# A change to a kernel

A Trainium2 kernel in raw Bass. Each change is traced through the code before it is run; then its result is given, and at the end why.

## The inputs

From the reference program:

~~~python
D_MODEL = 1024
BATCH = 1
SEQ = 512
DEPTH = 1
N_META = 16
ATT_HEADS = 4
ATT_HEAD_DIM = 64
ATT_V_DIM = 2 * ATT_HEAD_DIM
REC_HEADS = 4
REC_DK = 128
REC_DV = 128
ATT_WIDTH = ATT_HEADS * ATT_V_DIM
REC_WIDTH = REC_HEADS * REC_DV
MIX_WIDTH = ATT_WIDTH + REC_WIDTH
COL_SIZES = (
    ATT_HEADS * 2 * ATT_HEAD_DIM,
    ATT_HEADS * 2 * ATT_HEAD_DIM,
    ATT_WIDTH,
    REC_HEADS * REC_DK,
    REC_HEADS * REC_DK,
    REC_WIDTH,
    REC_WIDTH,
)
IN_COLS = sum(COL_SIZES)
SPLIT_POINTS = tuple(int(v) for v in np.cumsum(COL_SIZES)[:-1])
Q_BLOCK = 128
REC_CHUNK = 64
ROPE_THETA = 10000.0
PEER_HEADS = 8
PEER_QUERY_DIM = 256
N_KEYS = 128
N_EXPERTS = N_KEYS * N_KEYS
PEER_TOPK = 16
PEER_BLOCK = 128
EPS = 1e-6
EXPAND = 2
D_MIX = EXPAND * D_MODEL
D_SSD = D_MIX // 2
D_MLA = D_MIX - D_SSD
SSD_HEAD_DIM = 64
SSD_HEADS = D_SSD // SSD_HEAD_DIM
SSD_GROUPS = 2
SSD_HPG = SSD_HEADS // SSD_GROUPS
SSD_STATE = 128
CONV_WIDTH = 4
CHUNK = 128
MLA_HEADS = 8
D_FF = 2816
def setup_inputs(seed=0):
    out = dict(first_inputs(seed))
    for name, value in second_inputs(seed + 1).items():
        if name != "x":
            out[name + "_2"] = value
    return out
def setup_inputs(seed=0):
    import zlib
    import numpy as np
    out = dict(_drawn_inputs(seed))
    spreads = {}
    factors = {'rec_norm_w': 3.631,
     'diff_lambda_k2': 6.195,
     'diff_subln_w': 2.832,
     'final_norm_w': 2.75,
     'norm_ffn1_2': 2.745,
     'conv_b_2': 7.426,
     'd_skip_2': 28.158,
     'ssd_norm_w_2': 9.423,
     'q_norm_w_2': 8.0,
     'kv_norm_w_2': 3.312,
     'mla_norm_w_2': 9.015,
     'norm_ffn2_2': 3.38}
    for name, (base, spread) in spreads.items():
        noise = np.random.default_rng([zlib.crc32(name.encode()), seed]).standard_normal(out[name].shape)
        drawn = base * np.exp(spread * noise) if base else spread * noise
        out[name] = __import__('jax').numpy.asarray(drawn.astype(out[name].dtype))
    for name, factor in factors.items():
        out[name] = (out[name] * factor).astype(out[name].dtype)
    return out
~~~

## The kernel

This version passes the check below. Parts that the changes do not touch are left out, as marked.

~~~python
import math
from contextlib import ExitStack
import concourse.bass as bass
import numpy as np
from concourse import mybir
F32 = mybir.dt.float32
F32R = mybir.dt.float32r
U32 = mybir.dt.uint32
I32 = mybir.dt.int32
ALU = mybir.AluOpType
ACT = mybir.ActivationFunctionType
AX = mybir.AxisListType
P = 128
D = 1024
KC = D // P
T = 512
# ... lines 17 to 20 left out
BANK = 512
# ... lines 22 to 24 left out
AH, AHD, AV = 4, 64, 128
RH, RK = 4, 128
SUB = 16
LAM0 = 0.2
PH, TOPK, NK = 8, 16, 128
# ... lines 30 to 32 left out
SH, SHD, SG, SN = 16, 64, 2, 128
HPG = SH // SG
MH, NOPE, ROPE, MV = 8, 64, 32, 128
QKD = NOPE + ROPE
QL, KVL = 384, 256
class Chain:
    def __init__(self, engine, semaphore, start):
        self.engine, self.semaphore, self.count, self.base = engine, semaphore, start, 0
# ... lines 41 to 62 left out
        self.core, self.name, self.handle = core, name, core.sem(name)
        self.base = core.sems[name][1]
    def at(self, n):
        return self.base + n
    def used(self, n):
        self.core.sems[self.name][1] = self.base + n
NAMES = {}
LIMIT = 229344
# ... lines 71 to 73 left out
def sbuf(nc, ctx, name, shape, dtype=F32):
    return ctx.enter_context(nc.sbuf_tensor(numbered(name), shape, dtype))
class Scratch:
    def __init__(self, nc, offset, end=None):
        self.nc, self.offset, self.end = nc, offset, end
    def sbuf(self, name, shape, dtype=F32):
        made = self.nc.alloc_sbuf_tensor_at(numbered(name), shape, dtype, offset=self.offset)
        self.offset += math.prod(shape[1:]) * 4 + 31 & ~31
        assert self.end is None or self.offset <= self.end, (name, self.offset, self.end)
        return made
# ... lines 84 to 86 left out
    def __init__(self, core, ctx, name, shape, scratch=None):
        def own(part):
            return sbuf(core.nc, ctx, part, shape, F32R) if scratch is None else scratch.sbuf(part, shape, F32R)
        self.high = own(f"{name}_high")
        self.low = own(f"{name}_low")
# ... lines 92 to 95 left out
def norm_to_features(core, x, ident, feat, scale, bias=None, meta=None, rstd_out=None, scratch=None, ahead=None):
# ... lines 97 to 99 left out
    with ExitStack() as ctx:
        def own(name, shape):
            return sbuf(nc, ctx, name, shape) if scratch is None else scratch.sbuf(name, shape)
        sq = own("norm_sq", [P, 2, D])
# ... lines 104 to 106 left out
        full = own("norm_full", [P, 4, T])
        banks = [psum(nc, ctx, f"norm_bank{i}", [P, BANK]) for i in range(7)]
        mbank = psum(nc, ctx, "norm_meta", [P, KC * NM])
        ss_clear, sq_done, sq_dve, ms_ready, rstd_ready, diag_ready, turned, whole, high, low = [
# ... lines 111 to 143 left out
        def _(dve):
# ... lines 145 to 154 left out
            dve.wait_ge(sq_dve.handle, sq_dve.at(n_tiles - SUMS_ACT))
            chain.link(dve.tensor_scalar(rstd[:, 0:n_tiles], ss[:, 0:n_tiles], 1.0 / D, EPS, ALU.mult, ALU.add))
            dve.reciprocal(rstd[:, 0:n_tiles], rstd[:, 0:n_tiles]).then_inc(ms_ready.handle, 1)
            dve.wait_ge(rstd_ready.handle, rstd_ready.at(1))
            for t in range(n_tiles):
                last = dve.tensor_scalar(diag[:, t, :], ident[:, :], rstd[:, t:t + 1], None, ALU.mult)
            last.then_inc(diag_ready.handle, 1)
# ... lines 162 to 168 left out
            for f in range(0 if bias is None else KC + 1):
                if f < KC:
# ... lines 171 to 173 left out
                    dve.tensor_scalar(full[:, f % 4, :], banks[f % 7][:, :], scale[:, f:f + 1], bias[:, f:f + 1],
                                      ALU.mult, ALU.add).then_inc(whole.handle, 1)
# ... lines 176 to 191 left out
        def _(pe):
            pe.wait_ge(diag_ready.handle, diag_ready.at(1))
# ... lines 194 to 209 left out
def load_first(core, t, dram):
    nc = core.nc
    with ExitStack() as ctx:
# ... lines 213 to 218 left out
        dots, exps = core.sem("small_dots"), core.sem("small_exps")
# ... lines 220 to 224 left out
        def _(sp):
# ... lines 226 to 230 left out
            sp.dma_start(t.ffn_norm[:, :], dram["ffn_norm_cols"]).then_inc(loaded, 16)
# ... lines 232 to 242 left out
        def _(dve):
            chain = core.chain(dve, "dve_step")
            dve.wait_ge(loaded, 16 * n_loads)
            for n in range(2):
                last = dve.tensor_tensor_reduce(out=lam_junk[:, n, :], in0=lam_in[:, 2 * n, :], in1=lam_in[:, 2 * n + 1, :],
                                                scale=1.0, scalar=0.0, op0=ALU.mult, op1=ALU.add,
# ... lines 249 to 251 left out
            dve.tensor_tensor(lb_in[:, :, :], lb_in[:, :, :], lb_top[:, :].unsqueeze(1).broadcast_to([P, 2, RH]),
                              ALU.subtract).then_inc(dots, 1)
# ... lines 254 to 262 left out
        def _(act):
            act.wait_ge(c_in, 16)
            act.activation(t.c_col[:, :], t.c_col[:, :], ACT.Silu)
            act.wait_ge(dots, 1)
# ... lines 267 to 277 left out
class Weights:
    RAW = 3
    def __init__(self, core, ctx, name, slabs, rooms=None, ring=2):
# ... lines 281 to 288 left out
        self.high, self.low, self.used = [Signal(core, f"{name}_{n}") for n in ("high", "low", "used")]
# ... lines 290 to 308 left out
    def split_low(self, dve, n):
        size = self.taken(self.slabs[n])
        dve.wait_ge(self.high.handle, self.high.at(n + 1))
        dve.tensor_tensor(self.w.low[:, n % self.RING, 0:size], self.raw[:, n % self.RAW, 0:size],
                          self.w.high[:, n % self.RING, 0:size].bitcast(F32), ALU.subtract).then_inc(self.low.handle, 1)
# ... lines 314 to 317 left out
    def high_first(self, act):
        for n in range(self.RING):
            self.split_high(act, n)
    def low_first(self, dve):
        for n in range(self.RING):
            self.split_low(dve, n)
        self.split = self.RING
# ... lines 325 to 334 left out
def project(core, feat, weights, moves, beside=None, beside_dve=None, before_moves=None, beside_act=None, beside_pe=None,
            banks_used=8):
    nc = core.nc
    BANKS = banks_used
    slabs = weights.slabs
    N = len(slabs)
    with ExitStack() as ctx:
        banks = [psum(nc, ctx, f"proj_bank{i}", [P, BANK]) for i in range(BANKS)]
        out_done, moved = [Signal(core, f"proj_{n}") for n in ("out_done", "moved")]
        low, used, taken = weights.low, weights.used, weights.taken
# ... lines 345 to 432 left out
        turned, swung_done = core.sem("rope_turned"), core.sem("rope_swung")
# ... lines 434 to 480 left out
        project(core, feat, weights, moves, beside, beside_dve, beside_pe=beside_pe, banks_used=6)
def first_attention(core, t, dram):
    nc = core.nc
    scale = AHD ** -0.5
# ... lines 485 to 487 left out
    with ExitStack() as ctx:
# ... lines 489 to 498 left out
        scored, max_ready, exp_done, weighed, turned, turned_moved, summed, out_moved = [
            core.sem(f"att_{n}") for n in ("scored", "max", "exp", "weighed", "turned", "turned_moved", "summed", "out_moved")]
# ... lines 501 to 558 left out
        def move_turned(act, u):
# ... lines 560 to 563 left out
            act.activation(w_meta[:, u % 2, :], meta_turned(u), ACT.Copy).then_inc(turned_moved, 1)
            act.activation(w_turned[:, u % 2, 0:i + 1, :], turn_bank[:, 0:i + 1, :], ACT.Copy).then_inc(turned_moved, 1)
        @block.scalar
        def _(act):
            for u in range(N):
                for half in range(2):
                    act.wait_ge(max_ready, 2 * u + (2 if long(u) else half + 1))
                    if u >= 2:
                        act.wait_ge(weighed, u - 1)
                    for c, (src, at, n) in enumerate(pieces(u, half)):
                        last = act.activation(prob[:, u % 2, half, at:at + n], src, ACT.Exp, bias=stat[:, u % 2, half, 1:2],
                                              scale=scale, accum_out=stat[:, u % 2, half, 2 + c:3 + c])
# ... lines 576 to 580 left out
        def _(dve):
            chain = core.chain(dve, "dve_step")
            dve.wait_ge(mask_in, 16)
            def maxima(u):
                for half in range(2):
                    own = stat[:, u % 2, half, :]
                    dve.wait_ge(scored, 2 * u + (2 if long(u) else half + 1))
# ... lines 588 to 595 left out
                    dve.tensor_scalar(own[:, 1:2], own[:, 0:1], -scale, None, ALU.mult).then_inc(max_ready, 1)
# ... lines 597 to 622 left out
def gated_scan(core, t, dram):
    nc = core.nc
    PARTS = ((0, 1), (3, 4), (6, 7))
    GATES = ((2, 0.5), (5, 1.0), (8, 0.5))
# ... lines 627 to 630 left out
    W = RH * RK
    with ExitStack() as ctx:
# ... lines 633 to 644 left out
        keys = sbuf(nc, ctx, "keys_t", [P, 2, W])
# ... lines 646 to 685 left out
        def _(act):
# ... lines 687 to 698 left out
            def move_gate(u):
                act.wait_ge(gates_done, u + 1)
                act.activation(t.gate[:, u // 2, (u % 2) * BANK:(u % 2 + 1) * BANK], gate_bank[u % 2][:, :], ACT.Copy,
                               scale=GATES[u // 2][1]).then_inc(gates_moved, 1)
            def move_keys(m):
# ... lines 704 to 706 left out
                act.activation(keys[0:size(m), m % 2, :], k_bank[0:size(m), :], ACT.Copy).then_inc(k_moved, 1)
# ... lines 708 to 717 left out
            for n in range(TT):
                act.wait_ge(o_summed, n + 1)
                act.activation(t.rec[:, n, :], gate_bank[n % 2][:, :], ACT.Copy).then_inc(o_moved, 1)
        @block.vector
        def _(dve):
# ... lines 723 to 746 left out
            dve.tensor_tensor(real(kd).rearrange("p h (n s) -> p h n s", s=P),
                              tiles[:, :, :, P - 1:P].broadcast_to([P, RH, TT, P]), tiles, ALU.subtract).then_inc(decays, 1)
            def differences(lv):
# ... lines 750 to 754 left out
                dve.tensor_tensor(side(dst, b, True), side(real(cum), b, True), origin, ALU.subtract).then_inc(diffs, 1)
# ... lines 756 to 878 left out
def first_merge(core, t, dram, w_out, half, room, sq, beside):
    nc = core.nc
    W = 2 * P
    END = 54
    with ExitStack() as ctx:
        feat = room.sbuf("mixed_t", [P, KC, W])
        ss = room.sbuf("head_ss", [P, 2, KC])
        banks = [psum(nc, ctx, f"merge_bank{i}", [P, BANK]) for i in range(4)]
        w_loaded, squared, sums, ms_ready, rstd_ready, gates, scaled, turned, moved, out_done = [
# ... lines 888 to 901 left out
        def _(act):
            for i in range(2):
                if i:
                    act.wait_ge(sums.handle, sums.at(1))
                for part in range(2):
                    act.activation(sq[:, part * BANK:(part + 1) * BANK], part_of(i, part), ACT.Square)\
                       .then_inc(squared.handle, 1)
                beside.weights(act, 2 * i + 2)
            act.activation(t.rg[:, 2 * half:2 * half + 2, :], t.rg[:, 2 * half:2 * half + 2, :], ACT.Silu)\
               .then_inc(gates.handle, 1)
            beside.weights(act, 6)
            act.wait_ge(ms_ready.handle, ms_ready.at(1))
            act.activation(ss[:, :, :], ss[:, :, :], ACT.Sqrt).then_inc(rstd_ready.handle, 1)
            beside.weights(act, 14)
            for g in range(4):
                act.wait_ge(turned.handle, turned.at(g + 1))
                for f in (2 * g, 2 * g + 1):
                    act.activation(feat[:, f, :], banks[g][:, (f % 2) * W:(f % 2 + 1) * W], ACT.Copy,
                                   scale=t.mixed_scale[:, f:f + 1]).then_inc(moved.handle, 1)
# ... lines 921 to 923 left out
        def _(dve):
            chain = core.chain(dve, "dve_step")
            for i in range(2):
                dve.wait_ge(squared.handle, squared.at(2 * i + 2))
                dve.tensor_reduce(ss[:, i, :], sq[:, :].rearrange("p (h v) -> p h v", v=P), AX.X, ALU.add)\
                   .then_inc(sums.handle, 1)
                beside.dots(dve, 2 * i + 3)
            dve.wait_ge(sums.handle, sums.at(2))
            chain.link(dve.tensor_scalar(ss[:, :, :], ss[:, :, :], 1.0 / P, EPS, ALU.mult, ALU.add))
            dve.reciprocal(ss[:, :, :], ss[:, :, :]).then_inc(ms_ready.handle, 1)
            beside.dots(dve, 9)
            dve.wait_ge(rstd_ready.handle, rstd_ready.at(1))
            dve.wait_ge(gates.handle, gates.at(1))
            for i in range(2):
                for part in range(2):
# ... lines 939 to 943 left out
                    else:
                        chain.link(last)
                        dve.tensor_tensor(part_of(i, 1), part_of(i, 1), t.rg[:, 2 * half + i, :], ALU.mult)\
                           .then_inc(scaled.handle, 1)
                beside.dots(dve, 10 + i)
            for u in range(4):
                beside.dots(dve, 18 + 8 * (u + 1) + 1)
                tile, c = 2 * half + u // 2, u % 2
                dve.wait_ge(out_done.handle, out_done.at(u + 1))
                x = t.x[:, tile, c * BANK:(c + 1) * BANK]
                dve.tensor_tensor(x, x, banks[u][:, :], ALU.add)
            beside.dots(dve, END)
        @block.tensor
        def _(pe):
            beside.sums(pe, 12)
            pe.wait_ge(scaled.handle, scaled.at(4))
            for g in range(4):
                for f in (2 * g, 2 * g + 1):
                    for i in range(2):
                        src = part_of(i, f // 4)[:, (f % 4) * P:(f % 4 + 1) * P]
                        at = (f % 2) * W + i * P
                        last = pe.transpose(banks[g][:, at:at + P], src, t.ident[:, :])
                last.then_inc(turned.handle, 1)
                beside.sums(pe, 13 + g)
            beside.sums(pe, 18)
            pe.wait_ge(moved.handle, moved.at(KC))
            if half == 0:
                pe.wait_ge(w_loaded.handle, w_loaded.at(32))
            for u in range(4):
                i, c = u // 2, u % 2
                for k in range(KC):
                    last = pe.matmul(banks[u][:, :], feat[:, k, i * P:(i + 1) * P], w_out[:, c, k, :],
                                     start=(k == 0), stop=(k == KC - 1))
                    if k == KC - 1:
                        last.then_inc(out_done.handle, 1)
                    beside.sums(pe, 18 + 8 * u + k + 1)
            beside.sums(pe, END)
        for s, n in ((w_loaded, 32 * (half == 0)), (squared, 4), (sums, 2), (ms_ready, 1), (rstd_ready, 1), (gates, 1),
# ... lines 982 to 1001 stand in the diff
            sp.dma_start(row_w[:, :], dram["ffn_norm_w"].broadcast_to([P, D])).then_inc(row_in.handle, 16)
            weights.load_first(sp)
            sp.dma_start(keys[:, :, :], dram["peer_subkeys"]).then_inc(keys_in.handle, 16)
        @block.gpsimd
        def _(pool):
            beside.gathers(pool, END)
        @block.scalar
        def _(act):
            act.activation(sq[:, 0, :], t.x[:, first, :], ACT.Square, accum_out=ss[:, 0:1]).then_inc(sq_act.handle, 1)
# ... lines 1011 to 1020 stand in the diff
        def _(dve):
            chain = core.chain(dve, "dve_step")
            dve.tensor_tensor_reduce(out=sq[:, 1, :], in0=t.x[:, first + 1, :], in1=t.x[:, first + 1, :], scale=1.0,
                                     scalar=0.0, op0=ALU.mult, op1=ALU.add, accum_out=ss[:, 1:2]).then_inc(sq_dve.handle, 1)
            beside.dots(dve, 2)
            dve.wait_ge(sq_act.handle, sq_act.at(1))
            dve.wait_ge(sq_dve.handle, sq_dve.at(1))
            chain.link(dve.tensor_scalar(ss[:, :], ss[:, :], 1.0 / D, EPS, ALU.mult, ALU.add))
            dve.reciprocal(ss[:, :], ss[:, :]).then_inc(ms_ready.handle, 1)
            beside.dots(dve, 5)
            dve.wait_ge(rstd_ready.handle, rstd_ready.at(1))
# ... lines 1032 to 1057 stand in the diff
            beside.sums(pe, 6)
            pe.wait_ge(diag_ready.handle, diag_ready.at(1))
            for g in range(4):
                for f in (2 * g, 2 * g + 1):
                    for i in range(2):
                        last = pe.matmul(banks[g][:, f % 2, i * P:(i + 1) * P], t.x[:, first + i, f * P:(f + 1) * P],
                                         diag[:, i, :], start=True, stop=True)
                last.then_inc(turned.handle, 1)
# ... lines 1066 to 1072 stand in the diff
    nc = core.nc
    W = 2 * P
    QB, RING, PACE = 2 * PH, weights.RING, 7
    END = PACE * QB + 8
    with ExitStack() as ctx:
        q_bank = [psum(nc, ctx, f"query_bank{i}", [P, BANK]) for i in range(2)]
        s_bank = [psum(nc, ctx, f"score_bank{i}", [P, TT, NK]) for i in range(2)]
        q_moved, s_done, s_moved = [Signal(core, f"query_{n}") for n in ("moved", "scored", "scores_moved")]
        low, q_done = weights.low, weights.used
        block = ctx.enter_context(nc.Block(no_gpsimd_drain=True))
        @block.sync
        def _(sp):
            if half == 0:
                experts.load(sp, dram)
            for b in range(weights.loaded, QB):
                weights.load(sp, b)
        @block.gpsimd
        def _(pool):
# ... lines 1091 to 1097 stand in the diff
                if b >= 3:
                    act.wait_ge(s_done.handle, s_done.at(b - 2))
                act.activation(query[:, b % 3, :], q_bank[b % 2][:, 0:W], ACT.Copy).then_inc(q_moved.handle, 1)
                if b + RING < QB:
                    weights.split_high(act, b + RING)
                if half == 0 and b == 9:
                    experts.exponentials(act, 0)
# ... lines 1105 to 1111 stand in the diff
                    weights.split_low(dve, b + RING)
                if half == 0 and b >= 5:
                    experts.route(dve, 2)
                beside.dots(dve, PACE * b + 13)
                dve.wait_ge(s_done.handle, s_done.at(b + 1))
                at = 4 * half * PH + b
                dve.tensor_copy(scores[:, at:at + 2 * PH + 1:2 * PH, :], s_bank[b % 2][:, 0:2, :]).then_inc(s_moved.handle, 1)
            beside.dots(dve, END)
        @block.tensor
        def _(pe):
            def score(b):
                pe.wait_ge(q_moved.handle, q_moved.at(b + 1))
                if b >= 2:
                    pe.wait_ge(s_moved.handle, s_moved.at(b - 1))
                for i in range(2):
                    last = pe.matmul(s_bank[b % 2][:, i, :], query[:, b % 3, i * P:(i + 1) * P], keys[:, b, :], start=True,
                                     stop=True)
                last.then_inc(s_done.handle, 1)
            for b in range(QB):
# ... lines 1131 to 1133 left out
                for k in range(KC):
                    chunk = slice(k * P, (k + 1) * P)
                    last = product(pe, q_bank[b % 2][:, 0:W], weights.columns(b, chunk),
# ... lines 1137 to 1140 left out
                    if b and k == 4:
                        if b == 1:
                            pe.wait_ge(keys_in.handle, keys_in.at(16))
# ... lines 1144 to 1148 left out
        for s, n in ((keys_in, 16), (q_moved, QB), (s_done, QB), (s_moved, QB)):
            s.used(n)
        beside.advance(END)
class Alone:
    def gathers(self, pool, k):
        pass
    def dots(self, dve, k):
        pass
# ... lines 1157 to 1162 left out
class Experts:
    RING, UNITS, AHEAD = 6, TT * PH, 2
    SETS = AHEAD + 1
# ... lines 1166 to 1168 left out
    def __init__(self, core, ctx, t, hidden, scores, room):
        self.core, self.t, self.hidden, self.scores = core, t, hidden, scores
# ... lines 1171 to 1173 left out
        self.rows_end = room.offset
# ... lines 1175 to 1178 left out
        self.top = room.sbuf("top", [P, 2, TOPK])
# ... lines 1180 to 1197 left out
        self.dotted, self.diag_ready, self.slot_free, self.added = [
            core.sem(f"slot_{n}") for n in ("dotted", "diag_ready", "free", "added")]
# ... lines 1200 to 1220 left out
    def dots(self, dve, k):
        while self.n_dve < self.upto(k, self.LEAD_DVE):
            n = self.n_dve
            b, tile = n % self.RING, n // SLOTS
            if n == 0:
                self.route(dve, self.AHEAD * TOPK - self.steps_done)
            dve.wait_ge(self.got[b], 16 * (n // self.RING + 1))
            dve.tensor_tensor_reduce(out=self.rows[:, b, 0:D], in0=self.rows[:, b, 0:D], in1=self.hidden[:, tile, :],
                                     scale=1.0, scalar=0.0, op0=ALU.mult, op1=ALU.add,
                                     accum_out=self.hid[:, 0, b:b + 1]).then_inc(self.dotted, 1)
            self.route(dve, 1)
            if tile >= 1 and n % SLOTS == (1 if tile == TT - 1 else 5):
                self.add(dve, tile - 1)
            self.n_dve += 1
# ... lines 1235 to 1238 left out
    def weights(self, act, k):
        chain = self.core.chain(act, "act_step")
        while self.n_act < self.upto(k, self.LEAD_ACT):
# ... lines 1242 to 1249 left out
            chain.link(act.activation(self.hid[:, 2, b:b + 1], self.hid[:, 1, b:b + 1], ACT.Copy,
                                      scale=self.gates[:, unit % self.SETS, n % TOPK:n % TOPK + 1]))
            act.activation(self.diag[:, b, :], self.t.ident[:, :], ACT.Copy, scale=self.hid[:, 2, b:b + 1])\
               .then_inc(self.diag_ready, 1)
# ... lines 1254 to 1261 left out
    def sums(self, pe, k):
        while self.n_pe < self.upto(k, 0):
            n = self.n_pe
            b, tile = n % self.RING, n // SLOTS
            pe.wait_ge(self.diag_ready, n + 1)
# ... lines 1267 to 1284 left out
    def route_unit(self, unit):
        top, top_i, top_f, best, best_i, soft = self.top, self.top_i, self.top_f, self.best, self.best_i, self.soft
        part_i, part_f, hit, key, cand = self.part_i, self.part_f, self.hit, self.key, self.cand
        SETS, AHEAD = self.SETS, self.AHEAD
# ... lines 1289 to 1326 left out
        self.dve.tensor_scalar(soft[:, 0, :], best[:, :], best[:, 0:1], None, ALU.subtract).then_inc(self.logits, 1)
# ... lines 1328 to 1353 left out
        if unit >= SETS:
            self.dve.wait_ge(self.diag_ready, (unit - SETS + 1) * TOPK)
# ... lines 1356 to 1358 left out
def experts_and_feed_forward(core, t, dram, e, feat, rooms, scale_gate, w_gate, w_up, w_down, next_pieces):
    nc = core.nc
    W = 2 * P
# ... lines 1362 to 1378 left out
    full = rooms[0].sbuf("tile_full", [P, 2, 4, P])
# ... lines 1380 to 1385 left out
    with ExitStack() as ctx:
        down = [psum(nc, ctx, f"early_down{u}", [P, BANK]) for u in range(4)]
        g_bank, u_bank = e.y[1][:, 0:BANK], e.y[1][:, BANK:D]
        last_in, sums, means, roots, normed, turn_ready, turned, whole, high, featured = [
            core.sem(f"tile_{n}") for n in ("last_in", "sums", "means", "roots", "normed", "turn_ready", "turned", "whole",
                                            "high", "featured")]
        w_in = [core.sem(f"early_in{i}") for i in range(RAW)]
        w_high, w_low, used, silu_done, act_full, act_high, act_done, summed, scaled, added = [
            core.sem(f"early_{n}") for n in ("high", "low", "used", "silu", "full", "act_high", "act_done", "summed", "scaled",
# ... lines 1395 to 1419 left out
        def _(dve):
            chain = core.chain(dve, "dve_step")
            at = [begin]
            def finish(tile, part):
# ... lines 1424 to 1436 left out
                elif part in (5, 6):
# ... lines 1438 to 1442 left out
                    last.then_inc(whole, 1)
# ... lines 1444 to 1455 left out
            def piece_low(p):
                dve.wait_ge(w_high, p + 1)
                dve.tensor_tensor(w.low[:, p % RING, :], raw[:, p % RAW, :], w.high[:, p % RING, :].bitcast(F32),
                                  ALU.subtract).then_inc(w_low, 1)
# ... lines 1460 to 1462 left out
            for p, (kind, f) in enumerate(order):
                slots_to(FIRST + PACE * (p + 1) + 1)
                if kind == "up":
                    dve.wait_ge(silu_done, f + 1)
                    dve.wait_ge(used, p + 1)
                    dve.tensor_tensor(silu[:, f % 2, :], silu[:, f % 2, :], u_bank[:, 0:W], ALU.mult).then_inc(act_full, 1)
                if p + RING < N:
                    piece_low(p + RING)
                if kind == "up":
                    slots_to(FIRST + PACE * (p + 1) + 2)
                    dve.wait_ge(act_high, f + 1)
                    dve.tensor_tensor(act_t.low[:, f % 2, :], silu[:, f % 2, :], act_t.high[:, f % 2, :].bitcast(F32),
                                      ALU.subtract).then_inc(act_done, 1)
# ... lines 1476 to 1490 left out
        def _(act):
            at = [begin]
            def finish(tile, part):
# ... lines 1494 to 1506 left out
                else:
                    g = part - 4
                    act.wait_ge(whole, 2 * tile + g + 1)
# ... lines 1510 to 1517 left out
            def piece_high(p):
# ... lines 1519 to 1521 left out
                act.activation(w.high[:, p % RING, :], raw[:, p % RAW, :], ACT.Copy).then_inc(w_high, 1)
# ... lines 1523 to 1525 left out
            for p, (kind, f) in enumerate(order):
                slots_to(FIRST + PACE * (p + 1))
                if kind == "gate":
# ... lines 1529 to 1531 left out
                    act.activation(silu[:, f % 2, :], g_bank[:, 0:W], ACT.Silu).then_inc(silu_done, 1)
                if p + RING < N:
                    piece_high(p + RING)
                if kind == "up":
# ... lines 1536 to 1539 left out
                    act.activation(act_t.high[:, f % 2, :], silu[:, f % 2, :], ACT.Copy).then_inc(act_high, 1)
# ... lines 1541 to 1544 left out
        def _(pe):
            at = [begin]
            def finish(tile):
                pe.wait_ge(turn_ready, tile + 1)
                if tile:
                    pe.wait_ge(whole, 2 * tile)
# ... lines 1551 to 1596 left out
        self.block, self.banks, self.feat, self.pieces, self.ready, self.turn = block, banks, feat, pieces, ready, turn
def mixer_out(core, t, ctx, dram, m, a, act_t, weights, gate, scale, shift, feat, pieces, gap, room, head_room):
    nc = core.nc
    n_blocks, low, used = weights.n, weights.low, weights.used
# ... lines 1601 to 1603 left out
    sq = room.sbuf("out_sq", [P, 2, BANK])
# ... lines 1605 to 1607 left out
    full = room.sbuf("out_full", [P, 4, T])
    banks = [psum(nc, ctx, f"out_bank{u}", [P, BANK]) for u in range(2 * TT)]
    summed, scaled, added, squared, means, roots, diags, turned, whole, high, low_done = [
# ... lines 1611 to 1682 left out
    def turn(pe, f):
        pe.wait_ge(whole.handle, whole.at(f - 3))
# ... lines 1685 to 1689 left out
    def _(act):
        act.wait_ge(norm_in, 16)
        for f in range(MF):
            act.wait_ge(mix_turned, f + 1)
            act.activation(act_t.high[:, f, :], banks[6 + f % 2][:, :], ACT.Copy, scale=norm[:, f:f + 1]).then_inc(mix_high, 1)
# ... lines 1695 to 1708 left out
        for n, (first, end) in enumerate(groups):
# ... lines 1710 to 1716 left out
            act.activation(rstd[:, first:end], rstd[:, first:end], ACT.Sqrt).then_inc(roots.handle, 1)
        for f in range(KC):
            act.wait_ge(whole.handle, whole.at(f + 1))
            act.activation(feat.high[:, f, :], full[:, f % 4, :], ACT.Copy).then_inc(high.handle, 1)
    @block.vector
    def _(dve):
# ... lines 1723 to 1725 left out
        for f in range(MF):
            dve.wait_ge(mix_high, f + 1)
            dve.scalar_tensor_tensor(act_t.low[:, f, :], banks[6 + f % 2][:, :], norm[:, f:f + 1],
                                     act_t.high[:, f, :].bitcast(F32), ALU.mult, ALU.subtract).then_inc(mix_low, 1)
# ... lines 1730 to 1744 left out
        for n, (first, end) in enumerate(groups):
            for u in range(2 * first, 2 * end):
# ... lines 1747 to 1750 left out
                dve.tensor_tensor(gated[:, u % 2, :], banks[u][:, :], gate[:, cols], ALU.mult).then_inc(scaled.handle, 1)
# ... lines 1752 to 1754 left out
            dve.wait_ge(squared.handle, squared.at(2 * end))
# ... lines 1756 to 1763 left out
        for f in range(KC + 1):
            if f < KC:
# ... lines 1766 to 1768 left out
                dve.tensor_scalar(full[:, f % 4, :], banks[f % 4][:, :], scale[:, f:f + 1], shift[:, f:f + 1],
                                  ALU.mult, ALU.add).then_inc(whole.handle, 1)
            if f >= 1:
                dve.wait_ge(high.handle, high.at(f))
                dve.tensor_tensor(feat.low[:, f - 1, :], full[:, (f - 1) % 4, :], feat.high[:, f - 1, :].bitcast(F32),
                                  ALU.subtract).then_inc(low_done.handle, 1)
# ... lines 1775 to 1777 left out
class Pieces:
    RING = 4
    def __init__(self, core, ctx, sources, raw=None):
# ... lines 1781 to 1788 left out
    def place(self, core, ctx, scratch=None):
# ... lines 1790 to 1801 left out
    def low(self, dve, p):
        dve.wait_ge(self.high_done.handle, self.high_done.at(p + 1))
        dve.tensor_tensor(self.w.low[:, p % self.RING, :], self.raw[:, p % self.RING, :],
                          self.w.high[:, p % self.RING, :].bitcast(F32), ALU.subtract).then_inc(self.low_done.handle, 1)
# ... lines 1806 to 1808 left out
    def high_first(self, act):
        for p in range(self.RING):
            self.high(act, p)
    def low_first(self, dve):
        for p in range(self.RING):
            self.low(dve, p)
# ... lines 1815 to 1824 left out
class LastRows:
# ... lines 1826 to 1828 left out
        self.sq = room.sbuf("rows_sq", [P, 2, BANK])
# ... lines 1830 to 1854 left out
    def scale(self, dve, tile):
# ... lines 1856 to 1867 left out
def swiglu(core, t, gate, feat=None, first=0, pieces=None, joined=None, room=None, rows=None):
    nc = core.nc
    tiles = range(first, TT)
    W, UNITS = len(tiles) * P, 2 * len(tiles)
    with ExitStack() as ctx:
# ... lines 1873 to 1879 left out
        DOWN, R, SHARED = 2 * FB, Pieces.RING, max(0, UNITS - 4)
# ... lines 1881 to 1888 left out
        banks = down_bank + (g_bank + u_bank)[0:SHARED]
# ... lines 1890 to 1949 left out
        def _(act):
            if joined is None:
                pieces.high_first(act)
            for f in range(FB):
# ... lines 1954 to 1956 left out
                act.activation(silu[:, f % 2, :], g_bank[f % 2][:, 0:W], ACT.Silu).then_inc(silu_done.handle, 1)
                pieces.high(act, 2 * f + R)
                act.wait_ge(act_full.handle, act_full.at(f + 1))
                act.activation(act_t.high[:, f, :], silu[:, f % 2, :], ACT.Copy).then_inc(act_high.handle, 1)
# ... lines 1961 to 1966 left out
        def _(dve):
            if joined is None:
                pieces.low_first(dve)
            for f in range(FB):
# ... lines 1971 to 1976 left out
                dve.tensor_tensor(act_t.low[:, f, :], silu[:, f % 2, :], act_t.high[:, f, :].bitcast(F32),
                                  ALU.subtract).then_inc(act_done.handle, 1)
# ... lines 1979 to 1981 left out
            for u in range(UNITS):
# ... lines 1983 to 1987 left out
                dve.tensor_tensor(gated[:, u % 2, :], banks[u][:, :], gate[:, cols], ALU.mult).then_inc(scaled.handle, 1)
# ... lines 1989 to 2037 left out
        for dst, at, width in ((m.z, 0, BANK), (m.z, BANK, BANK), (m.latent, 0, QL), (m.latent, QL, KVL)):
# ... lines 2039 to 2116 left out
def ssd_prepare(core, t, dram, m):
    nc = core.nc
    XB = 8
    with ExitStack() as ctx:
# ... lines 2121 to 2125 left out
        sq = sbuf(nc, ctx, "lat_sq", [P, QL])
        squared = core.sem("lat_squared")
        bank = [psum(nc, ctx, f"prep_bank{i}", [P, BANK]) for i in range(4)]
        row_bank = [psum(nc, ctx, f"row_bank{i}", [P, TT, P]) for i in range(2)]
        small = psum(nc, ctx, "prep_small", [P, TT, 2, SH])
        consts, turned, moved_act, small_done, cb_done, cb_moved, rows_done, rows_used = [
            core.sem(f"prep_{n}") for n in ("consts", "turned", "moved_act", "small", "cb", "cb_moved", "rows",
# ... lines 2133 to 2176 left out
        def _(dve):
# ... lines 2178 to 2180 left out
            dve.tensor_copy(a_tok[:, :, :, :], small[:, :, :, :]).then_inc(small_moved, 1)
# ... lines 2182 to 2202 left out
            dve.tensor_tensor(to_end[:, :, :], a_last[:, :, :], a_tok[:, :, 1, :], ALU.subtract).then_inc(ends, 1)
# ... lines 2204 to 2212 left out
        def move(act, b):
# ... lines 2214 to 2216 left out
            act.activation(dst, src, ACT.Copy).then_inc(moved_act, 1)
# ... lines 2218 to 2236 left out
def ssd_chunks(core, t, dram, m, a):
    nc = core.nc
    G = HPG * SHD
    with ExitStack() as ctx:
# ... lines 2241 to 2279 left out
        def _(act):
# ... lines 2281 to 2284 left out
            act.activation(a.w_q_high[:, :, :], a.w_q[:, :, :], ACT.Copy).then_inc(a.w_q_split, 1)
# ... lines 2286 to 2324 left out
def mla_projection(core, t, dram, m, a):
# ... lines 2326 to 2328 left out
    with ExitStack() as ctx:
# ... lines 2330 to 2338 left out
        bank = [psum(nc, ctx, f"mla_bank{i}", [P, BANK]) for i in range(8)]
        k_in, v_in, turned, high, low, split_high, split_low, projected, proj_moved = [
            core.sem(f"mla_{n}") for n in ("k_in", "v_in", "turned", "high", "low", "split_high", "split_low", "projected",
                                           "proj_moved")]
# ... lines 2343 to 2352 left out
        def _(act):
            act.wait_ge(a.loads, 48)
            for f in range(NB):
                act.wait_ge(turned, f + 1)
                act.activation(lat.high[:, f, :], bank[f][:, :], ACT.Copy, scale=lat_norm[:, f:f + 1]).then_inc(high, 1)
            act.wait_ge(k_in, 16)
            act.activation(w_k[0][:, :, :], w_k_raw[:, :, :], ACT.Copy).then_inc(split_high, 1)
            for u, (kind, i, c) in enumerate(units):
                if u == 3:
                    act.wait_ge(v_in, 16)
                    act.activation(w_v[0][:, :, :, :], w_v_raw[:, :, :, :], ACT.Copy).then_inc(split_high, 1)
                act.wait_ge(projected, u + 1)
                if kind == "q":
                    act.activation(a.q[:, i, :], bank[u % 5][0:QKD, :], ACT.Copy).then_inc(proj_moved, 1)
                elif kind == "k":
                    act.activation(a.k[0:NOPE, i, :], bank[u % 5][0:NOPE, :], ACT.Copy).then_inc(proj_moved, 1)
                else:
                    act.activation(a.v[:, i, c * BANK:(c + 1) * BANK], bank[u % 5][:, :], ACT.Copy).then_inc(proj_moved, 1)
        @block.vector
        def _(dve):
# ... lines 2373 to 2375 left out
            for f in range(NB):
                dve.wait_ge(high, f + 1)
                dve.scalar_tensor_tensor(lat.low[:, f, :], bank[f][:, :], lat_norm[:, f:f + 1],
                                         lat.high[:, f, :].bitcast(F32), ALU.mult, ALU.subtract).then_inc(low, 1)
# ... lines 2380 to 2443 left out
def mla_attention(core, t, dram, m, a, ahead):
    nc = core.nc
    scale = 1.0 / math.sqrt(QKD)
# ... lines 2447 to 2449 left out
    with ExitStack() as ctx:
# ... lines 2451 to 2453 left out
        H = D // SG
        sq = m.z[:, 0, 0:H]
# ... lines 2456 to 2462 left out
        group_squared, mask_in, scored, max_ready, exp_done, turned, turned_moved, summed, out_moved = [
            core.sem(f"mat_{n}") for n in ("group_squared", "mask_in", "scored", "max", "exp", "turned", "turned_moved", "summed", "out_moved")]
# ... lines 2465 to 2539 left out
        def _(dve):
# ... lines 2541 to 2550 left out
            for u, (h, i) in enumerate(units):
# ... lines 2552 to 2556 left out
                dve.tensor_scalar(stat[:, u % SR, 1:2], stat[:, u % SR, 0:1], -scale, None, ALU.mult).then_inc(max_ready, 1)
# ... lines 2558 to 2568 left out
def second_mixer_and_feed_forward(core, t, dram, out):
# ... lines 2570 to 2572 left out
    with ExitStack() as outer:
# ... lines 2574 to 2614 left out
        with ExitStack() as mla:
# ... lines 2616 to 2621 left out
            top = LIMIT - 4 * TT * D
# ... lines 2623 to 2633 left out
        feat = Parts(core, outer, "ffn_feat", [P, KC, T], late)
        joined = mixer_out(core, t, outer, dram, m, a, mixed_feat, weights, t.gate[:, 1, :], t.scale[:, 2, :],
                           t.shift[:, 2, :], feat, pieces,
                           Scratch(nc, nc.sbuf_base, parts_at), Scratch(nc, top, LIMIT), Scratch(nc, start, z_end))
        rows = LastRows(core, t, Scratch(nc, mixed_at, mixed_at + 32 * KC * T), dram["norm_final_2"], out)
# ... lines 2639 to 2641 left out
def build(nc, dram, out):
    NAMES.clear()
    with ExitStack() as ctx:
        core = Core(nc, ctx)
# ... lines 2646 to 2648 left out
        t.scale = sbuf(nc, ctx, "mod_scale", [P, 3, KC])
        t.shift = sbuf(nc, ctx, "mod_shift", [P, 3, KC])
        t.gate = sbuf(nc, ctx, "mod_gate", [P, 3, D])
        t.ffn_norm = sbuf(nc, ctx, "ffn_norm", [P, KC])
        feat = Parts(core, ctx, "peer_feat", [P, KC, T], Scratch(nc, LIMIT - 8 * KC * T, LIMIT))
        with ExitStack() as first:
# ... lines 2655 to 2672 left out
            tables = Scratch(nc, LIMIT - 4 * (P + 2 * NT) - 64, LIMIT)
# ... lines 2674 to 2676 left out
            with ExitStack() as proj:
# ... lines 2678 to 2680 left out
                norm_to_features(core, t.x, t.ident, token_feat, t.mix_norm, meta=t.meta[:, :],
                                 scratch=Scratch(nc, fm_at, fm_at + 4 * 16 * NT), ahead=weights)
# ... lines 2683 to 2691 left out
            top = LIMIT - 8 * KC * T
            hidden_at = top - 4 * TT * D
            one = Scratch(nc, low, mixed_at)
            scores = one.sbuf("scores", [P, TT * 2 * PH, NK])
            rows_at = one.offset
            e = Experts(core, first, t, Scratch(nc, hidden_at, top).sbuf("hidden", [P, TT, D]), scores, one)
            e.table = dram["peer_table"]
            w_out = Scratch(nc, top, LIMIT).sbuf("w_out", [P, 2, KC, BANK])
            merge_sq_at = hidden_at + 4 * (TT - 1) * D
            def half_of(half, beside):
                first_merge(core, t, dram, w_out, half, Scratch(nc, behind, hidden_at),
                            Scratch(nc, merge_sq_at, top).sbuf("head_sq", [P, D]), beside)
                if half == 0:
                    room = Scratch(nc, rows_at, e.rows_end)
                    small = Scratch(nc, behind, hidden_at)
                else:
                    room = Scratch(nc, top, LIMIT)
                    small = Scratch(nc, mixed_at, hidden_at)
                half_feat = Parts(core, first, "half_feat", [P, KC, 2 * P], room)
                row_w = (room if half == 0 else small).sbuf("ffn_norm_row", [P, D])
                keys = small.sbuf("subkeys", [P, 2 * PH, NK])
                query = small.sbuf("query", [P, 3, 2 * P])
# ... lines 2714 to 2722 stand in the diff
            ffn1 = dram["ffn1_w_gate_2"], dram["ffn1_w_up_2"], dram["ffn1_w_down_2"][0]
            rooms = [Scratch(nc, mixed_at, hidden_at), Scratch(nc, low, low + 4 * TT * PH * NK),
                     Scratch(nc, hidden_at, hidden_at + 4 * 2 * D)]
            pieces = Pieces(core, ctx, feed_forward_pieces(*ffn1),
                            Scratch(nc, hidden_at - 16 * D, hidden_at).sbuf("piece_raw", [P, Pieces.RING, D]))
            experts_and_feed_forward(core, t, dram, e, feat, rooms, t.gate[:, 0, :], *ffn1, pieces)
        swiglu(core, t, t.gate[:, 0, :], feat=feat, first=2, pieces=pieces)
        core.start_over()
        second_mixer_and_feed_forward(core, t, dram, out)
def constants():
    i = np.arange(P)
    out = {"ident": np.eye(P, dtype=np.float32)}
    out["causal"] = np.where(i[None, :] <= i[:, None], 0.0, NEG).astype(np.float32)
    turn = np.zeros((P, P), np.float32)
    for d in range(P):
        base, r = d // AHD * AHD, d % AHD
# ... lines 2739 to 2770 left out
def lay_out(inputs):
# ... lines 2772 to 2790 left out
    small = np.zeros((D, P), np.float32)
    small[:, 0:SH], small[:, NOPE:QKD] = dt, rope
    a["w_small"] = feature_blocks(small)
# ... lines 2794 to 2815 left out
    dram = {}
    for name, a in arrays.items():
        dram[name] = nc.dram_tensor(f"in_{name}", a.shape, mybir.dt.from_np(a.dtype), kind="ExternalInput").ap()
# ... lines 2819 to 2822 left out
~~~

## The check

Each version is built for the chip and then run in the instruction-level simulator with its race detector on. The run must end, and the outputs must be finite and agree with the reference within bounds. A version can fail by a data race, a semaphore race, a deadlock, NaN or inf, wrong values, a read of memory that it has not written, or a refusal by the build. The simulator fills memory that was never written with NaN and refuses most reads of bytes that still belong to an earlier tile.

## Change 1, to the kernel above

~~~diff
--- before.py
+++ after.py
@@ -982,20 +982,19 @@
                      (scaled, 4), (turned, 4), (moved, KC), (out_done, 4)):
             s.used(n)
         beside.advance(END)
-def peer_features(core, t, dram, half, feat, room, hidden, row_w, beside, weights, keys, keys_in):
+def peer_features(core, t, dram, half, feat, sq_room, room, hidden, row_w, beside, weights, keys, keys_in):
     nc = core.nc
     W = 2 * P
     END = 18
     first = 2 * half
     with ExitStack() as ctx:
-        sq = room.sbuf("peer_sq", [P, 2, D])
+        sq = sq_room.sbuf("peer_sq", [P, 2, D])
         ss = room.sbuf("peer_ss", [P, 2])
         diag = room.sbuf("peer_diag", [P, 2, P])
-        full = room.sbuf("peer_full", [P, 2, 2, W])
         banks = [psum(nc, ctx, f"peer_bank{i}", [P, 2, W]) for i in range(4)]
-        row_in, sq_act, sq_dve, ms_ready, rstd_ready, diag_ready, turned, whole, high, low = [
+        row_in, sq_act, sq_dve, ms_ready, rstd_ready, diag_ready, turned, high = [
             Signal(core, f"peer_{n}") for n in ("row_in", "sq_act", "sq_dve", "ms_ready", "rstd_ready", "diag_ready2", "turned",
-                                                "whole", "high", "low")]
+                                                "high")]
         block = ctx.enter_context(nc.Block(no_gpsimd_drain=True))
         @block.sync
         def _(sp):
@@ -1011,10 +1010,14 @@
             beside.weights(act, 3)
             act.wait_ge(ms_ready.handle, ms_ready.at(1))
             act.activation(ss[:, :], ss[:, :], ACT.Sqrt).then_inc(rstd_ready.handle, 1)
+            if half == 0:
+                weights.high_first(act)
             beside.weights(act, 8)
             for g in range(4):
-                act.wait_ge(whole.handle, whole.at(g + 1))
-                act.activation(feat.high[:, 2 * g:2 * g + 2, :], full[:, g % 2, :, :], ACT.Copy).then_inc(high.handle, 1)
+                act.wait_ge(turned.handle, turned.at(g + 1))
+                for f in (2 * g, 2 * g + 1):
+                    act.activation(feat.high[:, f, :], banks[g][:, f % 2, :], ACT.Copy, scale=t.ffn_norm[:, f:f + 1])\
+                       .then_inc(high.handle, 1)
                 beside.weights(act, 9 + 2 * g)
             beside.weights(act, END)
         @block.vector
@@ -1032,26 +1035,18 @@
             for i in range(2):
                 last = dve.tensor_scalar(diag[:, i, :], t.ident[:, :], ss[:, i:i + 1], None, ALU.mult)
             last.then_inc(diag_ready.handle, 1)
+            beside.dots(dve, 8)
+            for f in range(KC):
+                dve.wait_ge(high.handle, high.at(2 * (f // 2) + 2))
+                dve.scalar_tensor_tensor(feat.low[:, f, :], banks[f // 2][:, f % 2, :], t.ffn_norm[:, f:f + 1],
+                                         feat.high[:, f, :].bitcast(F32), ALU.mult, ALU.subtract)
+                beside.dots(dve, 9 + f)
+            if half == 0:
+                weights.low_first(dve)
             dve.wait_ge(row_in.handle, row_in.at(16))
             for i in range(2):
                 dve.scalar_tensor_tensor(hidden[:, first + i, :], t.x[:, first + i, :], ss[:, i:i + 1], row_w[:, :],
                                          ALU.mult, ALU.mult)
-                beside.dots(dve, 7 + i)
-            for g in range(5):
-                if g < 4:
-                    dve.wait_ge(turned.handle, turned.at(g + 1))
-                    if g >= 2:
-                        dve.wait_ge(low.handle, low.at(g - 1))
-                    for f in (2 * g, 2 * g + 1):
-                        last = dve.tensor_scalar(full[:, g % 2, f % 2, :], banks[g][:, f % 2, :], t.ffn_norm[:, f:f + 1], None,
-                                                 ALU.mult)
-                    last.then_inc(whole.handle, 1)
-                if g >= 1:
-                    two = slice(2 * g - 2, 2 * g)
-                    dve.wait_ge(high.handle, high.at(g))
-                    dve.tensor_tensor(feat.low[:, two, :], full[:, (g - 1) % 2, :, :], feat.high[:, two, :].bitcast(F32),
-                                      ALU.subtract).then_inc(low.handle, 1)
-                beside.dots(dve, 9 + 2 * g)
             beside.dots(dve, END)
         @block.tensor
         def _(pe):
@@ -1066,7 +1061,7 @@
                 beside.sums(pe, 7 + g)
             beside.sums(pe, END)
         for s, n in ((row_in, 16), (sq_act, 1), (sq_dve, 1), (ms_ready, 1), (rstd_ready, 1), (diag_ready, 1),
-                     (turned, 4), (whole, 4), (high, 4), (low, 4)):
+                     (turned, 4), (high, KC)):
             s.used(n)
         beside.advance(END)
 def peer_scores(core, t, dram, half, feat, weights, keys, keys_in, query, scores, beside, experts):
@@ -1091,7 +1086,8 @@
             beside.gathers(pool, END)
         @block.scalar
         def _(act):
-            weights.high_first(act)
+            if half:
+                weights.high_first(act)
             for b in range(QB):
                 beside.weights(act, PACE * b + 8)
                 act.wait_ge(q_done.handle, q_done.at(b + 1))
@@ -1105,7 +1101,8 @@
             beside.weights(act, END)
         @block.vector
         def _(dve):
-            weights.low_first(dve)
+            if half:
+                weights.low_first(dve)
             for b in range(QB):
                 beside.dots(dve, PACE * b + 9)
                 if b + RING < QB:
@@ -2714,9 +2711,12 @@
                 slabs = [feature_slab(dram["peer_w_query"], b, [(0, 2 * P)], b) for b in range(2 * PH)]
                 raw_room = room if half == 0 else small
                 weights = Weights(core, first, "query", slabs, (raw_room, room))
-                norm_room = Scratch(nc, room.offset - 4 * 4 * D, room.end)
+                if half == 0:
+                    sq_room, norm_room = Scratch(nc, hidden_at + 4 * 2 * D, top), small
+                else:
+                    sq_room = norm_room = Scratch(nc, room.offset - 4 * 4 * D, room.end)
                 keys_in = Signal(core, "keys_in")
-                peer_features(core, t, dram, half, half_feat, norm_room, e.hidden, row_w, beside, weights, keys, keys_in)
+                peer_features(core, t, dram, half, half_feat, sq_room, norm_room, e.hidden, row_w, beside, weights, keys, keys_in)
                 peer_scores(core, t, dram, half, half_feat, weights, keys, keys_in, query, scores, beside, e)
             half_of(0, Alone())
             half_of(1, e)
~~~

### Trace

1. The hunks in diff order.
 - `peer_features` gains `sq_room`. `sq` moves there, `full` goes, and the signals `whole` and `low` go.
 - ACT: in half 0 `weights.high_first(act)` follows the Sqrt. The loop waits on `turned`, then writes `feat.high` from `banks[g]` with `scale=t.ffn_norm`. `high` now counts per feature block.
 - DVE: `dots(8)`, then eight `scalar_tensor_tensor` into `feat.low` from PSUM. In half 0 `low_first` follows, then the `hidden` rows.
 - Tail: `(high, KC)` replaces `(whole, 4), (high, 4), (low, 4)`.
 - `peer_scores`: `high_first` and `low_first` run only `if half`.
 - `half_of`: in half 0 `sq` lies at `hidden_at + 4 * 2 * D`, while `ss` and `diag` lie in `small`. In half 1 both rooms are the old one.

2. Counts of `high`. ACT increments twice per `g`, so 2, 4, 6, 8. DVE waits `high.at(2 * (f // 2) + 2)`: f=0,1 wait for 2, f=3 for 4, and f=6,7 for 8. The total is KC = 8, as `used` records. `turned` still gets 4, one per `g`, from PE. No printed wait on `whole` or on peer `low` remains, because both waits on `low` were inside the removed DVE loop. The bases for half 1 are therefore right.

3. Can two engines meet in a PSUM bank? Each `banks[g]` is [P, 2, 256] fp32, or 2048 bytes, exactly one bank. PE fills bank g with four matmuls and the last increments `turned`. The Trainium skill (TensorE page) says matmuls complete in program order, so `turned` covers all four. ACT reads bank g after `turned.at(g + 1)`. DVE reads bank g only after both ACT reads of it, since it waits for 2g+2. At f=2 DVE reads bank 1 after `high` 4, when ACT may be in bank 2. PE never returns to a bank in this block. No two engines share one at a time.

4. Operands. The DVE instruction has one PSUM tensor input, one SBUF tensor input `feat.high[:, f, :].bitcast(F32)` and an SBUF pointer scalar. The Trainium skill (PSUM page) limits VectorE to one tensor input from PSUM, and that holds. All shapes are [P, 256]. The same form writes `act_t.low` in `mixer_out`. ACT Copy with a column scale into an F32R part is also there.
 Values: high is x·norm rounded to the part's format and low is x·norm minus high, which is what `full` gave before. `t.ffn_norm` is loaded in `load_first`, far earlier.

5. Where does the new `sq` lie in half 0? `hidden` is [P, 4, 1024], 16384 bytes from `hidden_at` to `top`. `sq` starts at +8192 and takes 8192, ending exactly at `top`, so the assertion holds. It covers hidden tiles 2 and 3. In half 0 `first = 0`, so DVE writes tiles 0 and 1. Tiles 2 and 3 are written in half 1 with `first = 2`, after the intervening blocks. Could anything read them under `hidden` before that? In half 0 `beside` is `Alone`. In half 1 `dots` reads `self.hidden[:, tile, :]` with tile = n // SLOTS; the slots up to the end of `peer_features` are 54 + 18 = 72. `SLOTS` is not printed, but TOPK 16 times PH 8 gives 128 per tile, so tile is 0 there. `head_sq` covered tile 3 in the merge block, already finished. `w_out` starts at `top` and is untouched.

6. `ss` and `diag` in `small`. `keys` takes 8192, `query` 3072, `ss` 32 and `diag` 1024: 12320 bytes from `behind`, ending at `hidden_at` or raising the assertion. Before, the same room carried 11264, and the merge carried 8192 + 64. `hidden_at` is 229344 - 32768 - 16384 = 180192. The line that sets `behind` is left out, so the total cannot be formed. The growth is 1056 bytes. The allocations follow each other in one `Scratch`, so `diag` does not overlap the `keys` DMA in flight.

7. Is the ring room free for the early split? The old norm room was the last 16384 bytes of `room`, inside the weight allocations, which explains why splitting waited for the next block. Now in half 0 none of `sq`, `ss` or `diag` lies there. `half_feat`, `row_w` and the weights are successive allocations of `room`. So ACT writing `w.high` and DVE writing `w.low` meet no other user. In half 1 `sq`, `ss` and `diag` still overlap, and both splits stay in `peer_scores`. Dropping `full` shrinks that use to 8192 + 32 + 1024 = 9248, under 16384.

8. Do the splits have their data and order? SP issues `weights.load_first(sp)` in this same block, before the keys. ACT does both highs before its feature loop, with no wait on DVE beyond `ms_ready`. In `peer_scores` the remaining splits begin at b + RING = 2, so the numbers continue 0, 1, 2, ... with the same `Signal` base. `weights.load(sp, b)` from `weights.loaded` sees the raw slots freed earlier, not later. No cycle appears in half 0, where `Alone` does nothing.

9. Could half 1 deadlock through the expert slots? DVE waits and what it has done by then: before `high` 2, `dots(8)`; before `high` 4, `dots(10)`; before 6, `dots(12)`; before 8, `dots(14)`. ACT needs `weights(8)`, `weights(9)`, `weights(11)`, `weights(13)` to reach those. The first pair is equal, a margin of 0, where the old code had done `dots(9)` before waiting for `high` 1. Does equal suffice? At each block end DVE has only done `dots(END)` while ACT must finish `weights(END)`, so equality is enough at 54 and 72. The exact leads and exponential steps are left out, so this is support and not proof for slot 62.
 PE: before `turned` 1, 2, 3, 4 it does `sums(6)`, `sums(7)`, `sums(8)`, `sums(9)`, and ACT has done 8, 9, 11, 13 by those waits. ACT never waits on DVE here except through expert signals, and PE waits on DVE only for `diag_ready`, given before `dots(8)`. The route wait `(unit - SETS + 1) * TOPK` asks for slots already dotted, which ACT can weigh without the `high` loop being held by DVE. No cycle is found in the printed lines.

10. Neighbours on DVE. The `diag` writes, the `feat.low` writes and the `hidden` rows do not read each other. `hidden` reads `ss` after `rstd_ready` and `row_w` after `row_in.at(16)`, a wait that only moved down. `feat.low` now has no increment, and its reader is PE in the next block. The `hidden` writes already crossed that boundary with no increment. The Trainium skill does not describe the block exit, and its code is not printed; this crossing rests on the barrier that the code's block structure needs throughout.

11. Weighing. No certain fault was found. The two open points are the 1056 extra bytes before `hidden_at`, whose total cannot be formed, and the zero margin at `dots(8)` against `weights(8)`. The riskiest new access is ACT and DVE sharing `banks[g]` directly, closed by `dve.wait_ge(high.handle, high.at(2 * (f // 2) + 2))`. The early ring writes are closed by the move of `sq` into tiles 2 and 3 of `hidden` and of `ss` and `diag` into `small`. The forecast is that the version passes.

Verdict before the run: it passes the check (chance of passing: 79 in 100).

### Result

The version passed the check.

## Why change 1 passed

A near version failed with a data race:

~~~text
PsumBankConflict: PSUM bank conflict (core 0): DVE READ(peer_bank0) and the earlier Activation READ(peer_bank0) both use PSUM bank 4, partitions 0-31, and nothing orders them: the earlier instruction is Activation instruction #207 and engine DVE is only synchronized with Activation instructions through #206.
Prior Instruction I-3919 : ACT Activation out=[dt.float32r@half_feat_high_3887_set+256:[[2048, 128], [1, 256]]] in=[dt.float32@peer_bank0_set+256:[[512, 128], [1, 256]], 0, dt.float32@ffn_norm_set+1:[[8, 128], [1, 1]], 0] func=ActivationFunctionType.Copy  update:S[peer_high]++1
[cut]
~~~

From that version to this one:

~~~diff
--- before.py
+++ after.py
@@ -1038,5 +1038,5 @@
             beside.dots(dve, 8)
             for f in range(KC):
-                dve.wait_ge(high.handle, high.at(f + 1))
+                dve.wait_ge(high.handle, high.at(2 * (f // 2) + 2))
                 dve.scalar_tensor_tensor(feat.low[:, f, :], banks[f // 2][:, f % 2, :], t.ffn_norm[:, f:f + 1],
                                          feat.high[:, f, :].bitcast(F32), ALU.mult, ALU.subtract)
~~~

The change lets ACT and DVE both read `banks[g]` directly, where DVE alone used to read it and fill `full`. Each `peer_bank` is [P, 2, 256] fp32, or 2048 bytes. That is one whole PSUM bank holding features 2g and 2g+1.

The PSUM page gives the rule: two different engines may not access one bank × 32-partition quadrant at the same time, two reads included, even at disjoint columns. Ordering by data alone is therefore too weak. DVE must wait until ACT has left the bank, not only until its own feature is written.

The line `dve.wait_ge(high.handle, high.at(2 * (f // 2) + 2))` does this. It waits for 2, 2, 4, 4, 6, 6, 8, 8, so both ACT reads of a bank are complete before DVE's first read of it.

The near version waited `high.at(f + 1)`. At f = 0 it needed only 1, which left ACT's read for feature 1 free to run. The message shows this. ACT instruction #207 (I-3919) writes `half_feat_high` at +256 from `peer_bank0` at +256, which is feature 1. DVE was synchronized only through #206, likely feature 0's copy.

PE's writes are closed by `act.wait_ge(turned.handle, turned.at(g + 1))`, which DVE inherits through `high`.

The trace in hindsight. The forecast was right. Step 3 decided it: it sized the bank, ran the waits and ordered both engines by bank.

Step 2 is false in "both waits on `low` were inside the removed DVE loop": that loop had one wait on peer `low`, `low.at(g - 1)`, and the wait on `whole` stood in ACT's loop. Step 9 is false in "ACT never waits on DVE here except through expert signals": ACT also waits on `ms_ready`, which DVE increments, as step 8 says. Neither alters the finding.

Steps 6, 8, 9 and 10 rested partly on left-out lines: `behind`, `split_high`, the leads and the block exit. The pass settles that the 1056 extra bytes fit, and in the simulator that `dots(8)` against `weights(8)` does not deadlock. It settles nothing on a chip.

To carry over. When a change makes a second engine read a PSUM tile directly, check that its wait covers every access the first engine makes to that bank and quadrant, unless something else orders that access after the read, and not only the slice whose result it needs; two reads of disjoint columns still conflict.
